# A change to a kernel

A Trainium2 kernel in raw Bass. Each change is traced through the code before it is run; then its result is given, and at the end why.

## The inputs

From the reference program:

~~~python
D_MODEL = 1024
BATCH = 1
SEQ = 256
DEPTH = 2
N_MIXERS = 2
N_CONV_LAYERS = (DEPTH + 1) // 2
N_ATTN_LAYERS = DEPTH // 2
N_HEADS = 16
HEAD_DIM = D_MODEL // N_HEADS
MOBA_BLOCK = 256
MOBA_TOP_K = 3
Q_CHUNK = 64
CONV_WIDTH = 31
D_FF = 4 * D_MODEL
N_MOD = 6
EPS = 1e-6
GRID_W = 64
CTX_LEN = 256
CHUNK = 128
A_WIDTH = 2 * D_MODEL
A_GROUPS = 8
A_GW = A_WIDTH // A_GROUPS
HEAD_DIM_2 = 64
N_HEADS_2 = D_MODEL // HEAD_DIM_2
N_KV_HEADS = N_HEADS_2 // 4
GQA_GROUP = N_HEADS_2 // N_KV_HEADS
B_WIDTH = N_HEADS_2 * HEAD_DIM_2
KV_WIDTH = N_KV_HEADS * HEAD_DIM_2
WINDOW = 128
ATT_BLOCK = 128
BAND = ATT_BLOCK + 2 * WINDOW
ROPE_AXIS_DIM = HEAD_DIM_2 // 2
ROPE_BASE = 10000.0
LN_EPS = 1e-5
NEG_INF = -1e30
_drawn_inputs = setup_inputs
def setup_inputs(seed=0):
    out = dict(first_inputs(seed))
    for name, value in second_inputs(seed + 1).items():
        if name != "x":
            out[name + "_2"] = value
    return out
def setup_inputs(seed=0):
    import zlib
    import numpy as np
    out = dict(_drawn_inputs(seed))
    spreads = {}
    factors = {'conv_b_in': 8.0,
     'conv_dw_b': 7.645,
     'conv_ln_b': 8.0,
     'conv_b_out': 8.0,
     'attn_q_norm_g': 8.0,
     'attn_k_norm_g': 6.382,
     'ctx_2': 8.0,
     'c_ctx_2': 4.108,
     'ada_b_2': 8.0,
     'ln_b_2': 4.027,
     'a_ln_g_2': 8.0,
     'a_ln_b_2': 8.0,
     'a_b_s_2': 8.0,
     'b_w_in_2': 2.703,
     'b_sink_2': 64.0,
     'b_w_out_2': 2.768}
    for name, (base, spread) in spreads.items():
        noise = np.random.default_rng([zlib.crc32(name.encode()), seed]).standard_normal(out[name].shape)
        drawn = base * np.exp(spread * noise) if base else spread * noise
        out[name] = __import__('jax').numpy.asarray(drawn.astype(out[name].dtype))
    for name, factor in factors.items():
        out[name] = (out[name] * factor).astype(out[name].dtype)
    return out
~~~

## The kernel

This version passes the check below. Parts that the changes do not touch are left out, as marked.

~~~python
import math
from contextlib import ExitStack
import numpy as np
import concourse.bass as bass
from concourse import mybir
P = 128
D = 1024
KT = D // P
T = 256
UC = 256
UNIT = KT * UC
RING = 4
SPLITS = 2
PAIRS = 3
HEADS = 16
DH = D // HEADS
# ... lines 17 to 27 left out
SCALE = 1.0 / math.sqrt(DH)
# ... lines 29 to 36 left out
UNITS = []
# ... lines 38 to 60 left out
B_OUT = len(UNITS)
# ... lines 62 to 129 left out
JOINED += [B_OUT, B_OUT + 1, B_OUT + 2]
ON_X = ("w2", "wo", "b_out")
DRAINED = []
ACT_DONE = {}
X_DONE = {}
_n = {"act": 0, "dve": 0, "x": 0, "value": 0, "sum": 0}
for w, u in enumerate(UNITS):
    who = "value" if u[0] == "a_v" else "act" if u[0] in BY_ACT else "x" if u[0] in UPDATES else "dve"
    if u[0] in WITH_NEXT:
        DRAINED.append((who, _n[who] + 1))
    else:
        _n[who] += 4 * (u[1] % 2) if u[0] == "a_v" else UPDATES.get(u[0], 1)
        ACT_DONE[w], X_DONE[w] = _n["act"], _n["x"]
# ... lines 143 to 145 left out
        DRAINED.append((who, _n[who]))
# ... lines 147 to 153 left out
FIRST_OF_SET = {CONV_OUT: 1, MLP0: 2, QKV: 3, WO: 4, MLP1: 5, MIX_A: 7, MIX_B: 8, B_OUT: 10}
AHEAD = {MLP0 + 1: 1, QKV + 1: 0, MLP1 + 1: 1, MIX_B + 1: 2}
BEHIND = (WO + 1, B_OUT + 1)
# ... lines 157 to 162 left out
for _first, _norm in ((CONV_OUT, 2), (QKV - 4, 3), (WO, 4), (MIX_B - 4, 5), (B_OUT, 7)):
# ... lines 164 to 177 left out
for _name, _k in (
# ... lines 179 to 181 left out
    ("a_ln_b", 16), ("sink", HEADS), ("conv_dw", STEPS * SHIFTS * KT),
# ... lines 183 to 186 left out
CONST = {}
_c = 0
for _name, _k in (("ident", P), ("ones", P), ("head_ones", P), ("perm", P), ("slopes", 1), ("block", CHANS),
# ... lines 190 to 200 left out
def build(nc, stream, first_in, cols_in, cond_in, const_in, x_in, ctx_in, ws_in, bs_in, out):
    with ExitStack() as ctx:
        def sb(name, shape, dt=F32):
            return ctx.enter_context(nc.sbuf_tensor(name, shape, dt))
        def sem(name):
            return ctx.enter_context(nc.semaphore(name))
# ... lines 207 to 213 left out
        V = sb("V", [P, 8192])
# ... lines 215 to 227 left out
        neg_sink = sb("neg_sink", [P, HEADS])
# ... lines 229 to 240 left out
        prod = ctx.enter_context(nc.psum_tensor("prod", [P, PAIRS, 1024], F32))
        misc = ctx.enter_context(nc.psum_tensor("misc", [P, 2, 512], F32))
        XH, XL = X_both[:, 0], X_both[:, 1]
        FH, FL = F_both[:, 0], F_both[:, 1]
        def stat_rows(n):
            if n == 6:
                return GX[:, 0:T], GX[:, T:2 * T], GX[:, 2 * T:3 * T], misc[:, 1, :]
            return rows[:, 0, :], rows[:, 1, :], rows[:, 2, :], misc[:, 0, :]
# ... lines 249 to 251 left out
        def rs_row(n):
            return prod[:, RS_PAIR[n], 0:T] if n in FIRST_MEAN else misc[:, 0, T:2 * T]
        ident = con[:, CONST["ident"]:CONST["ident"] + P]
# ... lines 255 to 277 left out
        V2 = V[:, 3072:4096].rearrange("p (t c) -> p t c", t=4)
        Q_hi = FH[:, 0:2048].rearrange("p (k t) -> p k t", k=KT)
        Q_lo = FL[:, 0:2048].rearrange("p (k t) -> p k t", k=KT)
        K_hi = FH[:, 2048:3072].rearrange("p (k t) -> p k t", k=2)
        K_lo = FL[:, 2048:3072].rearrange("p (k t) -> p k t", k=2)
        ROPED = [(Q[:, 2 * j:2 * j + 2, :], Q_hi[:, 2 * j:2 * j + 2, :], Q_lo[:, 2 * j:2 * j + 2, :])
                 for j in range(4)]
        ROPED.insert(3, (K2, K_hi, K_lo))
# ... lines 286 to 315 left out
        S2 = [flat[:, 0:3 * 513].rearrange("p (b n) -> p b n", b=3),
              cond[:, :, :].rearrange("p b n -> p (b n)")[:, 0:3 * 513].rearrange("p (b n) -> p b n", b=3)]
        PT2 = V[:, 6144:8192].rearrange("p (o b n) -> p o b n", o=2, b=2)
# ... lines 319 to 367 left out
        drained = {"act": sem("drained_act"), "dve": sem("drained_dve"), "x": x_updated,
# ... lines 369 to 405 left out
        o_gated = sem("o_gated")
# ... lines 407 to 421 left out
        pair_scored = sem("pair_scored")
        pair_max = sem("pair_max")
        pair_exp = sem("pair_exp")
        pair_inverse = sem("pair_inverse")
        scaled_dve = sem("scaled_dve")
        scaled_pool = sem("scaled_pool")
        pair_turned = sem("pair_turned")
        pair_copied = sem("pair_copied")
        pair_out = sem("pair_out")
# ... lines 431 to 433 left out
        roped_lo = sem("roped_lo")
        block = ctx.enter_context(nc.Block())
        def pair(w):
            return prod[:, w % PAIRS, :]
        def conv_bank(j):
            if j == 3:
                return tiles(CONV_OUT - 1, T)
            bank = prod[:, 2, 0:2 * T] if j == 2 else misc[:, j, :]
            return bank.rearrange("p (i t) -> p i t", i=2)
        def halves(w):
            if w in AHEAD:
                if AHEAD[w] == 2:
                    return XH[:, :, T:2 * T], XL[:, :, T:2 * T]
                c = UNIT * AHEAD[w]
                return [m[:, c:c + UNIT].rearrange("p (k c) -> p k c", k=KT) for m in (FH, FL)]
            return w_hi[:, w % SPLITS], w_lo[:, w % SPLITS]
        def value_order(c):
            return (0, 1, 2, 3) if c else (2, 3, 0, 1)
        def value_bank(c, t):
            if c % 2:
                return prod[:, 1, 512 * t:512 * (t + 1)] if t < 2 else misc[:, t - 2, :]
            return prod[:, 2 if t < 2 else 0, 512 * (t % 2):512 * (t % 2 + 1)]
        def shifted(j, a, g):
            return (U4[j][g][CHANS * a:CHANS * (a + 1), :, :],
# ... lines 458 to 463 stand in the diff
        @block.sync
        def _(sp):
            early_cols, early_con = COLS["conv_dw"], CONST["head_ones"]
            sp.dma_start(cond_row, cond_in[0:1, 0, :]).then_inc(cond_loaded, 16)
            sp.dma_start(con[:, 0:early_con], const_in[:, 0:early_con]).then_inc(params_loaded, 16)
            sp.dma_start(col[:, 0:early_cols], cols_in[:, 0:early_cols]).then_inc(params_loaded, 16)
            sp.dma_start(X[:, :, :], x_in).then_inc(x_loaded, 16)
            for i in range(len(FIRST_CHUNKS)):
                for n in (2 * i, 2 * i + 1):
                    sp.dma_start(first_at[n], first_in[n]).then_inc(first_loaded[n], 16)
                if i in (1, 3, 5):
                    n = i // 2
                    sp.dma_start(raw[:, n, :], stream[n]).then_inc(slot_loaded[n], 16)
            sp.dma_start(col[:, early_cols:], cols_in[:, early_cols:]).then_inc(late_loaded, 16)
            sp.dma_start(con[:, early_con:], const_in[:, early_con:RESIDENT]).then_inc(late_loaded, 16)
# ... lines 479 to 516 left out
        def _(act):
            A = nc.scalar.activation
            def split_hi(w):
# ... lines 520 to 523 left out
                A(halves(w)[0], places[PLACE[n]].rearrange("p (k c) -> p k c", k=KT),
                  ACT.Copy).then_inc(weight_hi, 1)
# ... lines 526 to 551 left out
            def shift_copies(j, groups=(1, 2, 3)):
                act.wait_ge(drained["dve"], DRAINED[2 * j + 1][1])
                if j >= 2:
                    act.wait_ge(conv_summed, 2 if 3 in groups and j == 3 else 1)
                for g in groups:
                    for a in range(SHIFTS):
                        to, of = shifted(j, a, g)
                        ins = A(to, of, ACT.Copy)
# ... lines 560 to 566 left out
            def copy_block(w):
# ... lines 568 to 577 left out
                A(dst, tiles(w, 2 * T)[:, :, T:2 * T], ACT.Copy).then_inc(block_copied, 1)
            def gelu_values(w, places):
                c = UNITS[w][1] // 2
                for n in places:
# ... lines 582 to 586 left out
                    A(VA[:, t, 512 * c:512 * (c + 1)], value_bank(c, t), ACT.Gelu_apprx_tanh)\
                        .then_inc(drained["value"], 1)
            def drain(w):
# ... lines 590 to 595 left out
                elif w in JOINED:
                    act.wait_ge(drained["sum"], DRAINED[w][1])
# ... lines 598 to 602 left out
                if kind == "conv_g":
                    j = u[1]
                    for i in range(2):
                        if j >= 1:
                            act.wait_ge(drained["dve"], DRAINED[w - 2][1])
                        A(EV[:, j % 2, i * T:(i + 1) * T], tiles(w, T)[:, i, :], ACT.Sigmoid,
                          bias=cl("conv_b_in", 8 + 2 * j + i)).then_inc(gate_sigmoid, 1)
                elif kind == "conv_out":
                    j = u[1]
                    act.wait_ge(mod_step, MOD_DONE[2])
                    if j < 2:
                        act.wait_ge(drained["dve"], DRAINED[CONV_OUT - 1][1])
# ... lines 615 to 623 left out
                elif kind == "w1":
# ... lines 625 to 630 left out
                    A(ei, ei if w in JOINED else tiles(w, T), ACT.Relu).then_inc(drained["act"], 1)
                    act.wait_ge(drained["act"], ACT_DONE[w])
                    A(ei, ei, ACT.Square).then_inc(f_sq, 1)
                    act.wait_ge(f_sq, f + 1)
                    A(F_hi[:, u[2] % 2, 2 * u[3]:2 * u[3] + 2, :], ei, ACT.Copy).then_inc(f_hi, 1)
                elif kind in ("q", "k"):
                    j = u[1]
                    dst, sq = (Q, H) if kind == "q" else (K1, C)
                    if w not in JOINED:
                        A(dst[:, 2 * j:2 * j + 2, :], tiles(w, T), ACT.Copy)
                    A(sq[:, 2 * j:2 * j + 2, :], dst[:, 2 * j:2 * j + 2, :] if w in JOINED else tiles(w, T),
                      ACT.Square).then_inc(drained["act"], 1)
                elif kind == "v":
                    j = u[1]
                    A(V1[:, :, UC * j:UC * (j + 1)],
                      pair(w)[:, 0:2 * UC].rearrange("p (t c) -> p t c", t=2), ACT.Copy)\
                        .then_inc(drained["act"], 1)
# ... lines 648 to 653 left out
                elif kind == "a_u":
# ... lines 655 to 657 left out
                    A(GU[j % 2], pair(w), ACT.Gelu_apprx_tanh).then_inc(drained["act"], 1)
                elif kind == "a_z":
# ... lines 660 to 666 left out
                    A(G_hi[:, 2 * (j % 4):2 * (j % 4) + 2, :], GU[j % 2].rearrange("p (i t) -> p i t", i=2),
                      ACT.Copy).then_inc(g_hi, 1)
                elif kind == "b_k":
                    A(K2[:, :, :], tiles(w, 2 * T), ACT.Copy).then_inc(drained["act"], 1)
                elif kind == "b_v":
                    A(V2[:, :, :], pair(w).rearrange("p (t c) -> p t c", t=4), ACT.Copy)\
                        .then_inc(drained["act"], 1)
                elif kind == "b_q":
                    j = u[1]
                    A(Q[:, 2 * j:2 * j + 2, :], tiles(w, T), ACT.Copy).then_inc(drained["act"], 1)
                elif kind == "b_z":
                    j = u[1]
                    if j >= 2:
                        act.wait_ge(drained["dve"], DRAINED[UNITS.index(("b_z", j - 2))][1])
# ... lines 681 to 685 left out
                if n in (2, 3, 4) and j == 2:
                    act.wait_ge(quarters_summed, n - 1)
                    A(quarters, misc[:, 1, 0:T], ACT.Copy, scale=1.0 / CHANS).then_inc(quarters_copied, 1)
# ... lines 689 to 700 left out
            def attention_1(a, b):
                for p in range(a, b):
                    if 5 <= p < KT + 5:
                        k = p - 5
                        act.wait_ge(alibi_out, k + 1)
                        A(XH[:, k, 0:T], misc[:, k % 2, 0:T], ACT.Copy).then_inc(acts_hi, 1)
# ... lines 707 to 711 left out
                            A(S1[off][:, b, a:c], S1[off][:, b, a:c], ACT.Exp,
                              bias=sm[:, b, i:i + 1], scale=-1.0,
                              accum_out=sm[:, b, 4 + i:5 + i]).then_inc(alibi_exp, 1)
                    if p < KT:
                        exponents(0)
                    if 2 <= p < KT + 2:
                        h = p - 2
                        act.wait_ge(alibi_turned, 2 * h + 1)
                        A(PT1[0][:, h % 2, :], prod[:, 1, 0:3 * P], ACT.Copy).then_inc(alibi_copied_act, 1)
                    if p < KT:
                        exponents(1)
                    if p == KT + 2:
                        split_hi(WO + 1)
            def roped_tiles_hi(a, b):
                for n in range(a, b):
                    src, hi, _ = ROPED[n]
# ... lines 728 to 736 stand in the diff
                    if p == 2:
                        roped_tiles_hi(4, 5)
                    if p >= 6 and p % 2 == 0:
# ... lines 740 to 747 stand in the diff
                            act.wait_ge(pair_max, 2 * p + off + 1)
# ... lines 749 to 755 stand in the diff
            def boundary(n):
                if n in (MLP0, QKV, MLP1):
                    i, s, shift = {MLP0: (2, 2, 3), QKV: (3, 3, 6), MLP1: (4, 5, 9)}[n]
                    rstd(i)
                    act.wait_ge(unit_done, n)
                    biased_hi(i, s, lambda k: mod1[:, shift, k:k + 1])
                elif n == CONV_OUT:
                    nc.scalar.preload_act_table(ACT.Sqrt)
                    square_pairs(1, CV, (0, 2, 4))
                    squares(1, CV, H, lambda k: act.wait_ge(centred, k + 1), (6, 7))
                    rstd(1)
                    for k in range(KT + 1):
                        if k < KT:
                            act.wait_ge(h_scaled, 8 + k + 1)
                            A(TS[:, k, :], H[:, k, :], ACT.Silu, bias=cl("conv_ln_b", k))\
                                .then_inc(silu_done, 1)
                        if k >= 1:
                            act.wait_ge(silu_done, k)
                            A(XH[:, k - 1, 0:T], TS[:, k - 1, :], ACT.Copy).then_inc(acts_hi, 1)
                elif n == WO:
                    attention_1(2, KT + 5)
                elif n == MIX_A:
                    act.wait_ge(row_sums, 1)
                    act.wait_ge(f_lo, 32)
                    A(RSB, misc[:, :, :].rearrange("p a (b c) -> p (a b) c", c=P), ACT.Copy)\
                        .then_inc(row_copied, 1)
                    act.wait_ge(acts_lo, SET[8])
                    A(X[:, :, :], X[:, :, :], ACT.Copy, scale=ALPHA).then_inc(x_scaled, 1)
                elif n == MIX_B:
# ... lines 785 to 787 left out
                    A(rows[:, 2, :], rs_row(5), ACT.Copy).then_inc(rs_copied, 1)
                elif n == B_OUT:
                    attention_2(2, HEADS + 5)
# ... lines 791 to 793 left out
            A(cond[:, 0, :], pair(2), ACT.Copy).then_inc(cond_ready, 1)
            act.wait_ge(params_loaded, 32)
            A(beta_x[:, :], cl("ln_b_2", 0, 8), ACT.Copy, scale=ALPHA).then_inc(beta_ready, 1)
# ... lines 797 to 801 left out
            for q in range(4):
# ... lines 803 to 808 left out
                A(XH[:, 2 * q:2 * q + 2, 0:T], H[:, 2 * q:2 * q + 2, :], ACT.Copy).then_inc(acts_hi, 2)
            split_hi(FIRST_UNITS)
            for s in range(FIRST_UNITS, NW + 2):
# ... lines 812 to 817 left out
                if s == B_OUT + 1:
                    attention_2(0, 2)
# ... lines 820 to 826 left out
                if s == MIX_B:
                    act.wait_ge(groups_summed, 1)
                    A(groups_5, misc[:, 0, T:2 * T], ACT.Copy, scale=1.0 / CHANS).then_inc(groups_copied, 1)
                if FIRST_UNITS < s < NW and s not in AHEAD and s not in BEHIND and s != CONV_OUT:
                    split_hi(s)
                if s in (MIX_B + 2, MIX_B + 4):
                    c = T if s == MIX_B + 2 else 0
                    act.wait_ge(groups_summed, 2 if s == MIX_B + 2 else 3)
                    A(groups_6, misc[:, 1, c:c + T], ACT.Copy, scale=1.0 / CHANS).then_inc(groups_copied, 1)
# ... lines 836 to 870 left out
                if s == CTX_AT + 4:
                    act.wait_ge(acts_lo, SET[7])
                    A(C[:, :, :], C[:, :, :], ACT.Copy, scale=ALPHA).then_inc(x_scaled, 1)
# ... lines 874 to 891 left out
        def _(pool):
            scale = nc.gpsimd.tensor_scalar
            def set_sink(p):
                for off in range(2):
                    h = head_of(p // 2, off)
                    scale(S2[off][:, p % 3, 512:513], cl("sink", h), -1.0, None, ALU.mult)\
                        .then_inc(sink_set, 1)
            pool.wait_ge(params_loaded, 32)
            scale(neg_sink[:, :], cl("sink", 0, HEADS), -1.0, None, ALU.mult).then_inc(sink_negated, 1)
            for j in range(4):
                pool.wait_ge(drained["dve"], DRAINED[2 * j + 1][1])
# ... lines 903 to 916 left out
            for p in range(HEADS):
                pool.wait_ge(pair_inverse, p + 1)
                m = S2[1][:, p % 3, 0:512]
                scale(m, m, sm[:, p % 3, 5:6], None, ALU.mult).then_inc(scaled_pool, 1)
                if p + 3 < HEADS:
                    set_sink(p + 3)
        @block.vector
        def _(dve):
# ... lines 925 to 1050 left out
            def take_first_mean(n, src, count):
                dve.wait_ge(first_summed, FIRST_INDEX[n] + 1)
                ts(first_mu, misc[:, 0, T:2 * T], 1.0 / (P * FIRST_MEAN[n]), None, ALU.mult).then_inc(mean_ready, 1)
# ... lines 1054 to 1066 left out
            def take_rest_mean(n, src, eps):
                m = FIRST_INDEX[n]
                off = misc[:, 1, T:2 * T].unsqueeze(1).broadcast_to([P, 2, T])
# ... lines 1070 to 1075 left out
                ts(token_rs[:, :], misc[:, 0, 0:T:P], 1.0 / D, eps, ALU.mult, ALU.add).then_inc(var_prep, 1)
                dve.wait_ge(rest_turned, m + 1)
                ts(mean, prod[:, RS_PAIR[n], 0:T:P], 1.0 / D, None, ALU.mult).then_inc(var_prep, 1)
# ... lines 1079 to 1084 left out
                stt(out=token_rs[:, :], in0=prod[:, RS_PAIR[n], 512:512 + T:P], scalar=1.0 / D, in1=less,
# ... lines 1086 to 1095 left out
            def variance(n, eps):
                _, var, _, bank = stat_rows(n)
                dve.wait_ge(stat_done, STAT_DONE[n])
                if n in BY_TOKEN:
                    var, bank = token_rs[:, :], misc[:, :, 0]
# ... lines 1101 to 1144 left out
            def join(w):
# ... lines 1146 to 1150 left out
                dve.wait_ge(block_copied, DRAINED[w][1])
                tt(dst, tiles(w, T), dst, ALU.add).then_inc(drained["sum"], 1)
            def drain(w, parts=(0, 1)):
# ... lines 1154 to 1159 left out
                if kind == "conv_g":
# ... lines 1161 to 1168 left out
                    ins.then_inc(drained["dve"], 1)
# ... lines 1170 to 1182 left out
                elif kind in ("w2", "wo", "b_out"):
# ... lines 1184 to 1186 left out
                    for i in range(2):
# ... lines 1188 to 1192 left out
                        if w in JOINED:
                            dve.wait_ge(drained["sum"], DRAINED[w][1])
# ... lines 1195 to 1211 left out
                elif kind == "a_v":
# ... lines 1213 to 1216 left out
                    for n, t in enumerate(value_order(c)):
                        dve.wait_ge(drained["value"], 4 * c + n + 1)
# ... lines 1219 to 1251 left out
                elif kind == "b_z":
# ... lines 1253 to 1256 left out
                    tt(SZ[:, 2 * j:2 * j + 2, :], tiles(w, T), ei, ALU.mult)\
                        .then_inc(drained["dve"], 1)
# ... lines 1259 to 1263 left out
            def rope(bank, dst, index):
# ... lines 1265 to 1269 left out
                tt(r, misc[:, bank, :].rearrange("p (i t) -> p i t", i=2), s2, ALU.mult)\
# ... lines 1271 to 1275 left out
            def roped_tiles_lo(a, b):
                for n in range(a, b):
                    src, hi, lo = ROPED[n]
                    dve.wait_ge(roped_hi, n + 1)
                    tt(lo, src, hi.bitcast(F32), ALU.subtract).then_inc(roped_lo, 1)
            def qk_norm(w):
                if w == QKV + 4:
                    dve.wait_ge(q_sum, 1)
                    ts(rq, misc[:, 0, 0:T], 1.0 / DH, EPS, ALU.mult, ALU.add).then_inc(q_prep, 1)
# ... lines 1285 to 1289 left out
                if w in (QKV + 6, QKV + 7):
                    for b in range(2):
# ... lines 1292 to 1294 left out
                        tt(dst, dst, misc[:, b, :].rearrange("p (i t) -> p i t", i=2), ALU.mult)\
                            .then_inc(q_final, 1)
                if w == QKV + 8:
                    dve.wait_ge(k_sum, 1)
                    ts(rk, misc[:, 0, 0:T], 1.0 / DH, EPS, ALU.mult, ALU.add).then_inc(k_prep, 1)
                    dve.wait_ge(k_prep, 1)
                    vec.reciprocal(rk, rk).then_inc(k_prep, 1)
                if w in (QKV + 9, QKV + 10):
                    for b in range(2):
# ... lines 1304 to 1306 left out
                        stt(out=dst, in0=dst, scalar=gqk[:, 0:1],
                            in1=misc[:, b, :].rearrange("p (i t) -> p i t", i=2), op0=ALU.mult,
# ... lines 1309 to 1321 left out
            def mix_values(j):
# ... lines 1323 to 1328 left out
                for i in range(2):
                    stt(out=SM[:, i, :].rearrange("p (c q) -> p c q", c=4),
                        in0=misc[:, i, :].rearrange("p (c q) -> p c q", c=4),
# ... lines 1332 to 1336 left out
                dve.wait_ge(drained["act"], ACT_DONE[w])
                g = GU[j % 2]
                tt(g, g, SM[:, :, :].rearrange("p i t -> p (i t)"), ALU.mult).then_inc(g_dve, 1)
            def mix_gates(j, w):
# ... lines 1341 to 1345 left out
                tt(TZ, pair(w), TZ, ALU.mult).then_inc(drained["dve"], 1)
                dve.wait_ge(drained["dve"], DRAINED[w][1])
# ... lines 1348 to 1353 left out
            def attention_1(a, b):
                dve.wait_ge(params_loaded, 112)
                for p in range(a, b):
                    def maxima(off):
                        b = p % 3
                        slope = 2.0 ** (-8.0 * (2 * p + off + 1) / HEADS)
                        for t, (a, c) in enumerate(((0, P), (P, 3 * P))):
                            i = 2 * off + t
                            vec.tensor_tensor_reduce(
                                S1[off][:, b, a:c], score_pair(p)[:, 512 * off + a:512 * off + c],
# ... lines 1364 to 1370 left out
                    if p >= 5 and p < KT + 5:
                        k = p - 5
                        dve.wait_ge(acts_hi, SET[4] + k + 1)
                        tt(XL[:, k, 0:T], misc[:, k % 2, 0:T], XH[:, k, 0:T].bitcast(F32),
# ... lines 1375 to 1381 left out
                        dve.wait_ge(alibi_inverse, p)
                        for t, (a, c) in enumerate(((0, P), (P, 3 * P))):
                            m = S1[0][:, e, a:c]
                            ts(m, m, sm[:, e, 8 + t:9 + t], None, ALU.mult).then_inc(alibi_scaled_dve, 1)
                    if 2 <= p < KT + 2:
                        h = p - 2
                        dve.wait_ge(alibi_turned, 2 * h + 2)
                        vec.tensor_copy(PT1[1][:, h % 2, :], prod[:, 1, 512:512 + 3 * P])\
                            .then_inc(alibi_copied_dve, 1)
            def scale_even(p):
                e = (p - 1) % 3
                dve.wait_ge(pair_exp, 2 * p)
                vec.reciprocal(sm[:, e, 4:6], sm[:, e, 2:4]).then_inc(pair_inverse, 1)
                dve.wait_ge(pair_inverse, p)
                m = S2[0][:, e, 0:512]
                ts(m, m, sm[:, e, 4:5], None, ALU.mult).then_inc(scaled_dve, 1)
# ... lines 1398 to 1405 stand in the diff
                        if p >= 3:
                            dve.wait_ge(pair_turned, 2 * (p - 3) + 2)
# ... lines 1408 to 1417 stand in the diff
                    if p >= 5 and p % 2 == 1:
                        k = (p - 5) // 2
                        dve.wait_ge(pair_out, 2 * (k + 1))
                        tt(H[:, k, :], misc[:, k % 2, 0:T], SZ[:, k, :], ALU.mult).then_inc(o_gated, 1)
                    if p >= 6 and p % 2 == 0:
                        k = (p - 6) // 2
                        dve.wait_ge(acts_hi, SET[10] + k + 1)
                        tt(XL[:, k, 0:T], H[:, k, :], XH[:, k, 0:T].bitcast(F32), ALU.subtract)\
                            .then_inc(acts_lo, 1)
            def boundary(n):
                if n in (MLP0, QKV, MLP1):
                    i, s, scale, shift = {MLP0: (2, 2, 4, 3), QKV: (3, 3, 7, 6),
                                          MLP1: (4, 5, 10, 9)}[n]
                    variance(i, EPS)
                    scale_and_split(i, s, X, H, lambda k: mod1[:, scale, k:k + 1],
                                    lambda k: mod1[:, shift, k:k + 1])
# ... lines 1434 to 1474 left out
                elif n == B_OUT:
                    attention_2(2, HEADS + 5)
# ... lines 1477 to 1498 left out
            for s in range(FIRST_UNITS, NW + 2):
# ... lines 1500 to 1506 left out
                if s == B_OUT + 1:
                    attention_2(0, 2)
# ... lines 1509 to 1581 left out
        def _(pe):
            mm = nc.tensor.matmul
            def sum_tiles(bank, c, src, ready, which=range(KT), count=KT, done=stat_done):
                for k in which:
                    ready(k)
                    ins = mm(misc[:, bank, c:c + T], ones, src[:, k, :], start=(k == 0),
# ... lines 1588 to 1590 left out
            def token_columns(n):
                def column(out, src, b, start, stop):
                    return mm(out[:, P * b:P * (b + 1)], src[:, P * b:P * (b + 1)], ones, start=start, stop=stop)
                m = FIRST_INDEX[n]
                pe.wait_ge(squares_added, 3 * (m + 1))
                for b in range(2):
                    for k in range(2):
                        ins = column(misc[:, 0, 0:T], H[:, k, :], b, k == 0, k == 1)
                ins.then_inc(squares_turned, 1)
                pe.wait_ge(rest_added, REST_DONE[n])
                for b in range(2):
                    ins = column(prod[:, RS_PAIR[n], 0:T], rest, b, True, True)
                ins.then_inc(rest_turned, 1)
                pe.wait_ge(sq_ready, 8 * (n + 1))
                for b in range(2):
                    ins = column(prod[:, RS_PAIR[n], 512:512 + T], H[:, KT - 1, :], b, True, True)
                ins.then_inc(stat_done, 1)
                mm(misc[:, 1, T:2 * T], ones, rest, start=True, stop=True).then_inc(rest_summed, 1)
# ... lines 1609 to 1611 left out
            def early_sums(n, j):
# ... lines 1613 to 1616 left out
                elif n == 7:
                    pe.wait_ge(o_gated, KT)
                    sum_tiles(0, T, X, lambda k: pe.wait_ge(x_updated, XU_B + k + 1), which,
                              FIRST_MEAN[7], first_summed)
                else:
                    if j == 2:
                        pe.wait_ge(quarters_copied, n - 1)
                        for b in range(2):
                            mm(misc[:, b, 0:P], quarters[:, P * b:P * (b + 1)], ones,
                               start=True, stop=False, skip_group_check=True)
                    for k in which:
                        pe.wait_ge(sq_ready, 8 * n + k + 1)
                        for b in range(2):
                            ins = mm(misc[:, b, 0:P], H[:, k, P * b:P * (b + 1)], ones,
# ... lines 1631 to 1633 left out
            def keep_busy(w, count):
                for _ in range(count):
                    mm(tiles(w, T)[:, 0, :], ones, con[:, 0:T], start=True, stop=True)
            def spread_rstd(n):
                pe.wait_ge(rstd_ready, n + 1)
                for b in range(2):
                    ins = mm(rs_row(n)[:, P * b:P * (b + 1)], token_rs[:, b:b + 1].broadcast_to([P, P]),
                             ident, start=True, stop=True)
                ins.then_inc(rstd_spread, 1)
            def group_sums(bank, c, src, ready, which, last):
                for k in which:
                    ready(k)
                    g = k % 4
                    ins = mm(misc[CHANS * g:CHANS * (g + 1), bank, c:c + T], ones[:, 0:CHANS], src[:, k, :],
# ... lines 1648 to 1650 left out
            def group_total(n, bank, c, src, done):
                pe.wait_ge(groups_copied, n)
                mm(misc[:, bank, c:c + T], ones, src, start=True, stop=True).then_inc(done, 1)
            def conv(j):
# ... lines 1655 to 1657 left out
                for i in range(2):
                    for q in range(STEPS):
                        for g in range(SHIFTS):
                            ins = mm(conv_bank(j)[CHANS * g:CHANS * (g + 1), i, :],
# ... lines 1662 to 1670 left out
            def three(out, lhs_hi, lhs_lo, rhs_hi, rhs_lo, start, stop):
                mm(out, lhs_hi, rhs_hi, start=start, stop=False)
                mm(out, lhs_hi, rhs_lo, start=False, stop=False)
                return mm(out, lhs_lo, rhs_hi, start=False, stop=stop)
            def joined(out, lhs_hi, lhs_lo, rhs, start, stop):
                mm(out.rearrange("p (h t) -> p h t", h=2), lhs_hi, rhs, start=start, stop=stop)
                return mm(out[:, 0:T], lhs_lo, rhs[:, 0, :], start=False, stop=stop, skip_group_check=True)
            def first_part(w, q):
# ... lines 1679 to 1681 left out
                for k in (2 * q, 2 * q + 1):
                    for i in range(2):
                        c = UC * k + P * i
                        ins = mm(tiles(w, T)[:, i, :], raw[:, w, c:c + P], H[:, k, :], start=(k == 0), stop=(k == KT - 1))
                if q == 3:
                    ins.then_inc(unit_done, 1)
            def inside(w, i, k):
                if w in QUARTERS_IN and (i, k) == (1, 5 if w == MLP1 - 1 else 1):
                    n = QUARTERS_IN[w]
                    pe.wait_ge(sq_ready, 8 * n + 4)
                    for g in range(4):
                        ins = mm(misc[CHANS * g:CHANS * (g + 1), 1, 0:T], ones[:, 0:CHANS], H[:, g, :],
# ... lines 1694 to 1703 left out
            def unit(w):
# ... lines 1705 to 1709 left out
                if w >= PAIRS and kind != "a_v":
                    who, n = DRAINED[w - PAIRS]
                    if UNITS[w - PAIRS] == ("a_v", 5):
                        n = 14
                    pe.wait_ge(drained[who], n)
# ... lines 1715 to 1728 left out
                if kind == "a_v":
# ... lines 1730 to 1735 left out
                    for t, k in order:
                        if h == 0 and k == 0:
                            if c >= 2:
                                pe.wait_ge(drained["value"], 4 * (c - 2) + value_order(c - 2).index(t) + 1)
                            elif c == 1 and t >= 2:
                                pe.wait_ge(row_copied, 1)
                            else:
                                who, n = DRAINED[MIX_A - (1 if c else 2 if t >= 2 else 3)]
                                pe.wait_ge(drained[who], n)
                        if c == 0 and t == 0:
                            pe.wait_ge(acts_lo, SET[7] + 4 * h + k + 1)
                        ins = three(value_bank(c, t), XH[:, 4 * h + k, t * P:(t + 1) * P],
                                    XL[:, 4 * h + k, t * P:(t + 1) * P], wide_hi[:, k, :], wide_lo[:, k, :],
                                    h == 0 and k == 0, h == 1 and k == 3)
                        if h == 1 and k == 3 and t != value_order(c)[3]:
                            ins.then_inc(value_summed, 1)
                elif kind in ("v", "b_v"):
                    nt = 2 if kind == "v" else 4
                    order = [(t, k) for t in range(nt) for k in range(KT)]
                    for t, k in order:
# ... lines 1756 to 1762 stand in the diff
                else:
                    if kind == "w2":
                        pe.wait_ge(f_lo, 16 * u[1] + 4 * (u[2] + 1))
                        hi, lo, nt = F_hi[:, u[2] % 2], F_lo[:, u[2] % 2], T
                        both = F_both[:, :, KT * T * (u[2] % 2):KT * T * (u[2] % 2 + 1)]\
                            .rearrange("p h (k t) -> p h k t", k=KT)
                    elif kind == "a_out":
                        pe.wait_ge(g_lo, 4 * (u[1] + 1) - (u[2] == 0))
                        hi, lo, nt = G_hi, G_lo, 2 * T
                    else:
                        nt = 2 * T if kind in ("a_u", "a_z", "b_k") else T
                        hi, lo, both = XH, XL, X_both
                    order = [(i, k) for i in range(2) for k in range(KT)]
                    if s is not None or u[-1] == 0:
                        order = [(i, k) for k in range(KT) for i in range(2)]
                    for i, k in order:
# ... lines 1779 to 1793 left out
            def head_sums(src, done):
                for parity in range(2):
                    for g in range(4):
                        ins = mm(misc[CHANS * g:CHANS * (g + 1), 0, 0:T], by_head[:, CHANS * parity:CHANS * (parity + 1)],
# ... lines 1798 to 1800 left out
            def head_spread(half, r, final, done):
                if half:
                    pe.wait_ge(final, 2)
                for parity in range(2):
                    for b in range(2):
                        g = 2 * half + b
                        ins = mm(misc[:, b, T * parity:T * (parity + 1)],
# ... lines 1808 to 1810 left out
            def after(w):
                kind = UNITS[w][0]
                if w == QKV + 4:
                    pe.wait_ge(params_loaded, 112)
                    pe.wait_ge(drained["act"], ACT_DONE[QKV + 3])
# ... lines 1816 to 1820 left out
                if w == QKV + 8:
                    pe.wait_ge(drained["act"], ACT_DONE[QKV + 7])
# ... lines 1823 to 1827 left out
                if (kind == "a_u" and UNITS[w][1]) or UNITS[w] == ("a_z", 0):
# ... lines 1829 to 1832 left out
                    for i in range(2):
                        for t in range(4):
                            c = UC * j + P * i
                            ins = mm(misc[:, i, P * t:P * (t + 1)], VA[:, t, c:c + P], WS[:, j, :],
                                     start=True, stop=True)
                    ins.then_inc(mixed, 1)
                if kind == "b_z":
                    j = UNITS[w][1]
                    pe.wait_ge(drained["act"], ACT_DONE[MIX_B + j])
                    if j >= 2:
                        pe.wait_ge(roped, 3 * (2 * j - 4) + 1)
                    mm(misc[:, ROPE_BANK[j], :], perm, Q[:, 2 * j:2 * j + 2, :], start=True, stop=True)\
                        .then_inc(turned, 1)
                    if j == 2:
                        pe.wait_ge(drained["act"], ACT_DONE[UNITS.index(("b_k", 0))])
                        pe.wait_ge(roped, 3 + 1)
                        mm(misc[:, 1, :], perm, K2[:, :, 0:T], start=True, stop=True)\
                            .then_inc(turned, 1)
            def attention_1(start, end):
                for p in range(start, end):
                    if p < KT:
                        if p % 2 == 0:
                            pe.wait_ge(k_final, p // 2 + 1)
                        if p < 2:
                            pe.wait_ge(drained["act"], ACT_DONE[WO - 3 + p])
                        if p >= 2:
                            pe.wait_ge(alibi_max, 4 * (p - 2) + 4)
                        for t, (a, c) in enumerate(((0, P), (P, 3 * P))):
                            for off in range(2):
                                r = 64 * off
                                ins = mm(score_pair(p)[:, 512 * off + a:512 * off + c],
                                         Q[r:r + DH, p, P * t:P * (t + 1)], K1[r:r + DH, p, 0:c - a],
                                         start=True, stop=True)
                        ins.then_inc(alibi_scored, 1)
                    if 2 <= p < KT + 2:
                        h = p - 2
                        if p == 2:
                            pe.wait_ge(drained["act"], ACT_DONE[WO - 1])
                        for off in range(2):
# ... lines 1872 to 1874 left out
                            for c in range(3):
                                o = 512 * off + P * c
                                ins = nc.tensor.transpose(prod[:, 1, o:o + P],
                                                          S1[off][:, h % 3, P * c:P * (c + 1)], ident)
                            ins.then_inc(alibi_turned, 1)
                    if 3 <= p < KT + 3:
                        h = p - 3
                        pe.wait_ge(alibi_copied_act, h + 1)
                        pe.wait_ge(alibi_copied_dve, h + 1)
                        if h >= 2:
                            pe.wait_ge(acts_lo, SET[4] + h - 1)
                        for c, (t, a) in enumerate(((0, 0), (1, 0), (1, P))):
                            for off in range(2):
                                r = 64 * off
                                v = V1[:, a // P, DH * (2 * h + off):DH * (2 * h + off + 1)]
                                ins = mm(misc[r:r + DH, h % 2, P * t:P * (t + 1)], v,
# ... lines 1891 to 1941 stand in the diff
                        early_sums({MLP0: 2, QKV: 3, MLP1: 4}[n], j)
                elif n == CONV_OUT:
                    conv(1)
                    conv_sums(0)
                    conv(2)
                    conv_sums(1)
                    conv(3)
                    keep_busy(CONV_OUT + 1, 4)
                    token_columns(1)
                elif n == WO:
                    attention_1(2, KT + 4)
                elif n == MIX_A:
                    pe.wait_ge(params_loaded, 112)
                    pe.wait_ge(late_loaded, 32)
                    for g in range(2):
                        ins = mm(misc[:, g, :], ones, WS[:, 4 * g:4 * (g + 1), :], start=True, stop=True)
                    ins.then_inc(row_sums, 1)
# ... lines 1959 to 1965 stand in the diff
                ins = mm(prod[:, 2, 512 * b:512 * (b + 1)], ones[0:1, :], cond_row[:, 512 * b:512 * (b + 1)],
                         start=True, stop=True)
            ins.then_inc(cond_spread, 1)
            keep_busy(1, 9)
            pe.wait_ge(first_added, 2)
            for b in range(2):
                for k in range(2):
                    ins = mm(misc[:, b, 0:1], H[:, k, P * b:P * (b + 1)], ones[:, 0:1], start=(k == 0), stop=(k == 1))
            ins.then_inc(stat_done, 1)
            keep_busy(1, 2)
            spread_rstd(0)
            keep_busy(1, 5)
            pe.wait_ge(cond_ready, 1)
            first_part(0, 0)
            keep_busy(1, 3)
# ... lines 1981 to 2006 left out
def _units(f):
# ... lines 2008 to 2010 left out
    rows = np.concatenate([np.arange(DH * h, DH * (h + 1)) for h in order])
# ... lines 2012 to 2014 left out
    A = 2 * D
# ... lines 2016 to 2057 left out
def _params(f):
# ... lines 2059 to 2073 left out
    for name, key in (("qn_g", "attn_q_norm_g"), ("kn_g", "attn_k_norm_g")):
        out[0:DH, COLS[name]] = f[key][0]
        out[DH:, COLS[name]] = f[key][0]
    out[:, COLS["sink"]:COLS["sink"] + HEADS] = f["b_sink_2"][0][None, :]
    return out
def _constants():
# ... lines 2080 to 2083 left out
    put("ident", np.eye(P))
    put("ones", np.ones((P, P)))
    put("head_ones", (p[:, None] // DH == p[None, :] // DH).astype(np.float32))
# ... lines 2087 to 2091 left out
    for parity in range(2):
        by_head[p, parity, 2 * parity + p // DH] = 1.0
        for g in range(4):
            spread[CHANS * g + 2 * parity + p // DH, parity, p] = 1.0
    put("by_head", by_head.reshape(P, 2 * CHANS))
    put("spread", spread.reshape(P, 2 * P))
    h = np.arange(HEADS)
    slopes = np.zeros((P, 1))
    slopes[CHANS * (h // 4) + h % 4, 0] = SCALE * 2.0 ** (8.0 * (h + 1) / HEADS)
# ... lines 2101 to 2139 left out
~~~

## The check

Each version is built for the chip and then run in the instruction-level simulator with its race detector on. The run must end, and the outputs must be finite and agree with the reference within bounds. A version can fail by a data race, a semaphore race, a deadlock, NaN or inf, wrong values, a read of memory that it has not written, or a refusal by the build. The simulator fills memory that was never written with NaN and refuses most reads of bytes that still belong to an earlier tile. The race detector takes semaphore waits and drains, with what follows from them, as order. Queue order serves between TensorE's matmuls and transposes, except in the row-tile case below; on another engine it does not order a compute instruction's write after an earlier compute instruction's read, whatever the distance. It also counts as data races, when nothing orders them, two engines on one PSUM bank and 32-partition quadrant, reads included; two matmuls from different row tiles of one tiling mode into one bank and quadrant; and two Pool instructions in which different Q7 cores both read or both write the same 16 partitions, the cores being counted from each operand's start partition. A wait on an engine's compute instruction covers its earlier compute instructions. Most reads of SBUF or PSUM bytes last written under another tensor's name are refused, padding included.

## Change 1, to the kernel above

~~~diff
--- before.py
+++ after.py
@@ -458,6 +458,11 @@
                     U[CHANS * g:CHANS * (g + 1), 2 * j:2 * j + 2, a:a + REACH])
         def score_pair(p):
             return prod[:, 0 if p % 2 else 2, :]
+        def round_scores(p):
+            return prod[:, (p // 2 + 1 + p % 2) % 3 if p >= 2 else 2 * p, :]
+        def round_turned(h):
+            r = h // 2 + 1
+            return prod[:, (r + 1) % 3 if h % 2 else r % 3, :]
         def tiles(w, n):
             return pair(w).rearrange("p (i t) -> p i t", i=2)[:, :, 0:n]
         A_OUT_2 = UNITS.index(("a_out", 1, 0))
@@ -728,9 +733,11 @@
                     act.wait_ge(roped, 3 * (n + 1))
                     A(hi, src, ACT.Copy).then_inc(roped_hi, 1)
             def copy_turned(h):
+                if h >= 2:
+                    act.wait_ge(pair_out, h - 1)
                 for off in range(2):
                     act.wait_ge(pair_turned, 2 * h + off + 1)
-                    A(PT2[:, off, h % 2, :], prod[:, 1, 512 * off:512 * (off + 1)], ACT.Copy)\
+                    A(PT2[:, off, h % 2, :], round_turned(h)[:, 512 * off:512 * (off + 1)], ACT.Copy)\
                         .then_inc(pair_copied, 1)
             def attention_2(a, b):
                 for p in range(a, b):
@@ -740,8 +747,6 @@
                         k = (p - 6) // 2
                         act.wait_ge(o_gated, k + 1)
                         A(XH[:, k, 0:T], H[:, k, :], ACT.Copy).then_inc(acts_hi, 1)
-                    if p == 2:
-                        copy_turned(0)
                     if p < HEADS:
                         b = p % 3
                         for off in range(2):
@@ -749,7 +754,7 @@
                             act.wait_ge(sink_set, 2 * p + off + 1)
                             A(S2[off][:, b, :], S2[off][:, b, :], ACT.Exp, bias=sm[:, b, off:off + 1],
                               scale=-1.0, accum_out=sm[:, b, 2 + off:3 + off]).then_inc(pair_exp, 1)
-                    if 3 <= p < HEADS + 2:
+                    if 2 <= p < HEADS + 2:
                         copy_turned(p - 2)
                     if p == HEADS + 2:
                         split_hi(B_OUT + 1)
@@ -1398,8 +1403,8 @@
             def attention_2(a, b):
                 dve.wait_ge(sink_negated, 1)
                 for p in range(a, b):
-                    if p == 2:
-                        scale_even(2)
+                    if p % 2 == 0 and 2 <= p <= HEADS:
+                        scale_even(p)
                     if p < HEADS:
                         k, t, b = p // 2, p % 2, p % 3
                         dve.wait_ge(pair_scored, p + 1)
@@ -1408,10 +1413,10 @@
                         for off in range(2):
                             h = head_of(k, off)
                             vec.tensor_tensor_reduce(
-                                S2[off][:, b, 0:512], score_pair(p)[:, 512 * off:512 * (off + 1)],
+                                S2[off][:, b, 0:512], round_scores(p)[:, 512 * off:512 * (off + 1)],
                                 window[:, t, :], -SCALE, neg_sink[:, h:h + 1], ALU.add, ALU.min,
                                 sm[:, b, off:off + 1]).then_inc(pair_max, 1)
-                    if 1 <= p <= HEADS and p != 2:
+                    if p % 2 and p < HEADS:
                         scale_even(p)
                     if p == 2:
                         roped_tiles_lo(4, 5)
@@ -1756,7 +1761,7 @@
                         if w == WO - 1 and k == 0:
                             attention_1(t, t + 1)
                         if w == B_OUT - 1 and k == 0 and t >= 2:
-                            attention_2(t - 2, t - 1)
+                            pair_scores(t - 2)
                         ins = three(pair(w)[:, t * UC:(t + 1) * UC],
                                     XH[:, k, t * P:(t + 1) * P], XL[:, k, t * P:(t + 1) * P],
                                     wh[:, k, :], wl[:, k, :], k == 0, k == KT - 1)
@@ -1891,51 +1896,64 @@
                                          PT1[off][:, h % 2, P * c:P * (c + 1)],
                                          start=(c != 2), stop=(c != 1))
                         ins.then_inc(alibi_out, 1)
-            def attention_2(start, end):
-                for p in range(start, end):
-                    if p < HEADS:
-                        k, t = p // 2, p % 2
-                        if p < 2:
-                            pe.wait_ge(drained["dve"], DRAINED[B_OUT - 3 + p][1])
-                        if p >= 2:
-                            pe.wait_ge(pair_max, 2 * (p - 2) + 2)
-                        if p in (0, 2 * (KT - 2)):
-                            pe.wait_ge(roped_lo, 4 if p == 0 else 5)
-                        for term in range(3):
-                            for off in range(2):
-                                r = 64 * off
-                                q = (Q_lo if term == 1 else Q_hi)[r:r + DH, k, P * t:P * (t + 1)]
-                                key = (K_lo if term == 2 else K_hi)[r:r + DH, k // 4]
-                                ins = mm(score_pair(p)[:, 512 * off:512 * (off + 1)], q, key,
-                                         start=(term == 0), stop=(term == 2))
-                        ins.then_inc(pair_scored, 1)
-                    if 2 <= p < HEADS + 2:
-                        h = p - 2
-                        if h == 0:
-                            pe.wait_ge(drained["act"], ACT_DONE[B_OUT - 1])
-                        for off in range(2):
-                            pe.wait_ge(scaled_pool if off else scaled_dve, h + 1)
-                            if h >= 1:
-                                pe.wait_ge(pair_copied, 2 * (h - 1) + off + 1)
-                            for c in range(4):
-                                o = 512 * off + P * c
-                                ins = nc.tensor.transpose(prod[:, 1, o:o + P],
-                                                          S2[off][:, h % 3, P * c:P * (c + 1)], ident)
-                            ins.then_inc(pair_turned, 1)
-                    if p >= 3:
-                        h = p - 3
-                        k, t = h // 2, h % 2
-                        pe.wait_ge(pair_copied, 2 * (h + 1))
-                        if k >= 2:
-                            pe.wait_ge(o_gated, k - 1)
-                        for c in range(4):
-                            for off in range(2):
-                                g = 2 * (k // 4) + off
-                                ins = mm(misc[64 * off:64 * off + DH, k % 2, P * t:P * (t + 1)],
-                                         V2[:, c, DH * g:DH * (g + 1)],
-                                         PT2[:, off, h % 2, P * c:P * (c + 1)],
-                                         start=(c == 0), stop=(c == 3))
-                        ins.then_inc(pair_out, 1)
+            def pair_scores(p):
+                k, t = p // 2, p % 2
+                if p < 2:
+                    pe.wait_ge(drained["dve"], DRAINED[B_OUT - 2 - p][1])
+                elif p == 3:
+                    pe.wait_ge(pair_max, 2)
+                elif p % 2 == 0:
+                    pe.wait_ge(pair_max, 2 * p)
+                else:
+                    pe.wait_ge(pair_copied, 2 * (p - 4))
+                if p in (0, 2 * (KT - 2)):
+                    pe.wait_ge(roped_lo, 4 if p == 0 else 5)
+                for term in range(3):
+                    for off in range(2):
+                        r = 64 * off
+                        q = (Q_lo if term == 1 else Q_hi)[r:r + DH, k, P * t:P * (t + 1)]
+                        key = (K_lo if term == 2 else K_hi)[r:r + DH, k // 4]
+                        ins = mm(round_scores(p)[:, 512 * off:512 * (off + 1)], q, key,
+                                 start=(term == 0), stop=(term == 2))
+                ins.then_inc(pair_scored, 1)
+            def pair_turns(h):
+                if h == 0:
+                    pe.wait_ge(drained["act"], ACT_DONE[B_OUT - 1])
+                elif h % 2 == 0:
+                    pe.wait_ge(pair_copied, 2 * h)
+                elif h + 1 < HEADS:
+                    pe.wait_ge(pair_max, 2 * h + 4)
+                for off in range(2):
+                    pe.wait_ge(scaled_pool if off else scaled_dve, h + 1)
+                    for c in range(4):
+                        o = 512 * off + P * c
+                        ins = nc.tensor.transpose(round_turned(h)[:, o:o + P],
+                                                  S2[off][:, h % 3, P * c:P * (c + 1)], ident)
+                    ins.then_inc(pair_turned, 1)
+            def pair_values(h):
+                k, t = h // 2, h % 2
+                pe.wait_ge(pair_copied, 2 * (h + 1))
+                if k >= 2:
+                    pe.wait_ge(o_gated, k - 1)
+                for c in range(4):
+                    for off in range(2):
+                        g = 2 * (k // 4) + off
+                        ins = mm(misc[64 * off:64 * off + DH, k % 2, P * t:P * (t + 1)],
+                                 V2[:, c, DH * g:DH * (g + 1)],
+                                 PT2[:, off, h % 2, P * c:P * (c + 1)],
+                                 start=(c == 0), stop=(c == 3))
+                ins.then_inc(pair_out, 1)
+            def attention_2():
+                for r in range(1, HEADS // 2 + 2):
+                    for p in (2 * r, 2 * r + 1):
+                        if p < HEADS:
+                            pair_scores(p)
+                    for h in (2 * r - 2, 2 * r - 1):
+                        if h < HEADS:
+                            pair_turns(h)
+                    for h in (2 * r - 3, 2 * r - 2):
+                        if 0 <= h < HEADS:
+                            pair_values(h)
             def boundary(n):
                 if n in (MLP0, QKV, MLP1):
                     for j in (2, 3):
@@ -1959,7 +1977,7 @@
                 elif n == MIX_B:
                     token_columns(5)
                 elif n == B_OUT:
-                    attention_2(2, HEADS + 3)
+                    attention_2()
             pe.wait_ge(params_loaded, 32)
             pe.wait_ge(cond_sigmoid, 1)
             for b in range(2):
~~~

### Trace

1. Hunks in order.
 - Helpers: `round_scores(p)` and `round_turned(h)` choose one of the three `prod` pairs (two banks each).
 - ACT `copy_turned`: new wait on `pair_out` for h>=2; source becomes `round_turned(h)`.
 - ACT loop: `copy_turned(0)` moves from before Exp(2) to after it.
 - DVE: `scale_even(p)` stands before the maxima for even p up to 16, after them for odd p; the maxima read `round_scores(p)`.
 - PE in unit B_OUT-1: `pair_scores(t - 2)`, giving p = 0, 1.
 - PE: split into `pair_scores`, `pair_turns`, `pair_values`, driven by rounds r = 1..9, with new waits.
 - PE boundary: `attention_2()`.

2. Pair numbers.
 - `round_scores`, p = 0..15: 0,2,2,0,0,1,1,2,2,0,0,1,1,2,2,0.
 - `round_turned`, h = 0..15: 1,2,2,0,0,1,1,2,2,0,0,1,1,2,2,0.
 - PE order: s0 s1 | s2 s3 t0 t1 v0 | s4 s5 t2 t3 v1 v2 | s6 s7 t4 t5 v3 v4 | ... | s14 s15 t12 t13 v11 v12 | t14 t15 v13 v14 | v15.
 - Range(1, 10) reaches v15 at r=9 (2*9-3), and all sixteen of each kind occur once.

3. Do the first scores find their pairs free? Old `score_pair(0)` was pair 2 behind `DRAINED[B_OUT - 3]`, and `score_pair(1)` pair 0 behind `DRAINED[B_OUT - 2]`. `unit` uses `w % PAIRS`, so with the old pairing B_OUT-3 is pair 2, B_OUT-2 pair 0, B_OUT-1 pair 1. New s0 takes pair 0 and waits on `DRAINED[B_OUT - 2 - p]` = B_OUT-2; s1 takes pair 2 and waits on B_OUT-3. The swap matches. DVE's `attention_2(0, 2)` comes at s == B_OUT+1, after those drains, so the later threshold is not held up by `pair_scored`.

4. Is every later reuse of a pair waited for?
 - s2, pair 2 after s1: `pair_max` 4, maxima 0 and 1 done.
 - s3, pair 0 after s0: `pair_max` 2, two increments for p=0.
 - t0, pair 1 after b_v: `ACT_DONE[B_OUT - 1]`.
 - t1, pair 2 after s2: `pair_max` 2*1+4 = 6, through maxima 2.
 - s4, pair 0 after s3: 8. s5, pair 1 after t0: `pair_copied` 2.
 - t2, pair 2 after t1: `pair_copied` 4. t3, pair 0 after s4: `pair_max` 10.
 - s6, pair 1 after s5: 12. s7, pair 2 after t2: `pair_copied` 6. t4, pair 0 after t3: 8. t5, pair 1 after s6: `pair_max` 14.
 - s14, pair 2 after s13: 28. s15, pair 0 after t10: `pair_copied` 22, copies through h=10. t12, pair 1 after t11: 24. t13, pair 2 after s14: `pair_max` 30. t14, pair 2 after t13: 28.
 Each threshold names exactly the last reader.

5. t15 is left out by `elif h + 1 < HEADS`. It writes pair 0, last holding s15. Can it overtake maxima 15? It waits `scaled_dve` 16, signalled by `scale_even(16)`, which itself waits `pair_exp` 32; Exp(15) waited for `pair_max` 32. That closes it.

6. Row tiles and bank conflicts. Scores use row tiles 0 and 64, but `512 * off` keeps each in its own bank, and the same off always gets the same bank half. Transposes use all 128 rows; wherever they follow scores in a pair, or the reverse, step 4 has a reader's semaphore between. While ACT copies one bank of `round_turned(h)`, PE may be transposing into the other off's bank: a different bank, which the Trainium skill (PSUM) says does not collide. A new turn starts only after both offs of the pair are released. `misc` is used as before: v(h) writes bank k%2, the gate waits `pair_out` 2(k+1), and reuse waits `o_gated` k-1.

7. PT2 slot h%2: the old order no longer protects it automatically, since transposes can precede values. C(h) overwrites what v(h-2) read; `act.wait_ge(pair_out, h - 1)` counts v0..v(h-2). For h=2 it is 1, that is v0. Closed.

8. S2 and `sm`, slot p%3. Maxima p overwrite S2 of item p-3 after `pair_turned` 2(p-3)+2, both transposes. DVE order is now M0, M1, R0 (scale of item 0), R1, M2, M3, R2, R3, M4, M5, R4, R5, M6. Exp(p) writes `sm` 2:4, last read by the reciprocal of item p-3, already ahead of M(p). The reciprocal of item q writes `sm` 4:6, last read by Pool for q-3; M(q) waited for t(q-3), which waited for `scaled_pool`, and precedes it. Column 512 is reset by Pool after `pair_inverse`, itself after the Exp that read it.

9. Can the new orders deadlock? Early rounds: s2 needs M1; R1 needs Exp(1); M2 needs s2; M3 needs s3 and t0; t0 needs R0. t1 needs M2 and R1. Exp(2) then C0 needs M2 and t0, so v0 runs. s4 needs M3. C1 comes after Exp(3), needing M3, and t2 waits C1. No ring.
 Round r: s(2r) waits M(2r-1), which needs s(2r-1) and t(2r-4) of the former round. t(2r-2) waits C(2r-3), behind Exp(2r-1), and C(2r-3) needs v(2r-5), former round. R(2r-2) needs Exp(2r-2). M(2r) needs s(2r) and t(2r-3), former round; t(2r-1) needs M(2r) and R(2r-1). C(2r-2) sits behind Exp(2r) and needs v(2r-4), former round. v(2r-3) and v(2r-2) then go.
 Had M(2r+1) stood ahead of R(2r-1), it would have waited on t(2r-2); the even/odd rule puts R first.

10. The gates on DVE at odd p = 2r-1 need `pair_out` 2(r-2), values through 2r-5, former round; ACT's XH copy at p = 2r needs `o_gated` r-2, from that gate. Round 3: gate 0 at p=5 needs v1, issued in round 2. Round 5: v8 needs `o_gated` 3 from p=9, whose v5 is in round 4. Last: v15 needs 6, from p=15. DVE gates 6 and 7 fall at p=17, 19 within `HEADS + 5`; C14, C15 at ACT p=16, 17. No cycle.

11. Counts: `scale_even` runs for odd 1..15 and even 2..16, sixteen, as Pool and `scaled_dve` 16 require. `roped_lo` stays 4 at p=0 and 5 at p=12, where k=6 first reads `ROPED[4]`. Operands keep their shapes, with PSUM written by TensorE and read by DVE or ACT, all legal.

12. After attention, B_OUT writes pair 2 and B_OUT+1 pair 0. PE has passed `pair_copied` 32 for v15, so all turned data is copied, and every maximum precedes that. The PE main loop's placing of `boundary` is left out; set 10 activations come only from this attention, consistent with the unit following it.

13. Weighing: no fault was found. The riskiest access is the reuse of a pair across kinds, such as s15 over t10 and t15 over s15; `pair_copied` 2*(p-4) and `scaled_dve` 16 close them, and PT2 is closed by the new `pair_out` wait. The forecast is that the version passes.

Verdict before the run: it passes the check (chance of passing: 93 in 100).

### Result

The version passed the check. It also gave the right result on a Trainium2 chip.

## Why change 1 passed

A near version failed with a data race:

~~~text
RaceCondition: Single-core race (core 0)
WRITE(V) without proper synchronization with prior op READ(V) which is PE instruction #6260, but this WRITE is only synchronized with PE instructions through #6255.
Prior Instruction I-11498 :  PE Matmult wait:S[pair_copied]>=4 out=[dt.float32@misc_set+128:[[1024, 64], [1, 128]]] in=[dt.float32@V_set+6656:[[8192, 128], [1, 128]], dt.float32@V_set+3072:[[8192, 128], [1, 64]]] start_tensor_calc=True stop_tensor_calc=False tile_size=(128, 64) tile_position=(0, 0) 
[cut]
~~~

From that version to this one:

~~~diff
--- before.py
+++ after.py
@@ -734,4 +734,6 @@
                     A(hi, src, ACT.Copy).then_inc(roped_hi, 1)
             def copy_turned(h):
+                if h >= 2:
+                    act.wait_ge(pair_out, h - 1)
                 for off in range(2):
                     act.wait_ge(pair_turned, 2 * h + off + 1)
~~~

The most exposed access is the reuse of the `PT2` slot `h % 2`. In a round the new PE order is `pair_turns(2r-2)`, `pair_turns(2r-1)`, then `pair_values(2r-3)`, `pair_values(2r-2)`. So turn 3 is issued before values 1, and `pair_turned` >= 7 says nothing about values 1. Copy 3 overwrites slot 1, which values 1 reads. `act.wait_ge(pair_out, h - 1)` asks for 2 there, the increment of values 1; for h = 15 it asks for 14, through values 13. Even h is covered already: turn 2 follows values 0 on PE, and turn 4 follows values 2.

The near version lacks only that wait. Its message names a PE read with `wait:S[pair_copied]>=4`, which is `2 * (h + 1)` at h = 1. It reads V+6656, that is 6144 + 512 (off 0, slot 1), and writes misc+128 (k = 0, t = 1). The message does not name the writing instruction; it is likely the ACT copy of h = 3.

Before the change `attention_2` issued values h-2 one trip before turn h, so the `pair_turned` wait covered the read. The deciding rule is the check's: a wait on an engine's compute instruction covers its earlier compute instructions, not later ones. The code's order supplies the rest.

The trace in hindsight. The forecast was right. Step 7 decided it: it asked whether transposes can precede values and closed that with `act.wait_ge(pair_out, h - 1)`. Its worked case, h = 2, is already ordered by PE issue; the wait is needed at odd h from 3. Recounted and matching: both pair sequences, the PE order, thresholds 4, 2, 6, 8, 10, 12, 14, 28, 22, 24 and 30, sixteen `scale_even` calls, and the gates at p = 17 and 19. Steps 3 and 12 rested partly on left-out placing in the DVE and PE loops; the pass settles those doubts for the simulator, and the chip's right result is reported separately.

To carry over. When a change issues the producer of the next fill ahead of the reader of a double-buffered slot, recheck for each parity whether the writer's wait still covers that reader, or needs another wait that does, such as one on the reader's own semaphore.
